# A change to a kernel

A Trainium2 kernel in raw Bass. Each change is traced through the code before it is run; then its result is given, and at the end why.

## The inputs

From the reference program:

~~~python
D_MODEL = 1024
BATCH = 1
SEQ = 256
DEPTH = 2
CHUNK = 64
Q_BLOCK = 128
N_A_LAYERS = DEPTH // 2
N_B_LAYERS = DEPTH - N_A_LAYERS
SSM_GROUP = 16
SSM_GROUPS = D_MODEL // SSM_GROUP
SSM_STATE = 64
DT_MIN = 0.001
DT_MAX = 0.1
N_HEADS = 16
QK_NOPE_DIM = 64
QK_ROPE_DIM = 32
V_HEAD_DIM = 64
Q_LORA_RANK = 256
KV_LORA_RANK = 256
ROPE_THETA = 10000.0
ATTN_SCALE = 1.0 / math.sqrt(QK_NOPE_DIM + QK_ROPE_DIM)
D_FF = ((8 * D_MODEL + 3 * 256 - 1) // (3 * 256)) * 256
EPS = 1e-6
DEPTH_2 = 1
N_META = 16
BLOCK_Q = 128
META_PAD = BLOCK_Q - N_META
ATTN_HEADS = 8
HEAD_DIM = 64
ATTN_WIDTH = ATTN_HEADS * HEAD_DIM
CONV_GROUPS = 8
CONV_WIDTH = 512
CONV_K = 3
D_FF_2 = 2816
NORM_EPS = 1e-6
IN_SPLITS = (ATTN_WIDTH, ATTN_WIDTH, ATTN_WIDTH, ATTN_HEADS,
             CONV_WIDTH, CONV_WIDTH, CONV_WIDTH, D_MODEL, D_MODEL)
IN_COLS = ATTN_WIDTH * 3 + ATTN_HEADS + CONV_WIDTH * 3 + D_MODEL * 2
_drawn_inputs = setup_inputs
def setup_inputs(seed=0):
    out = dict(first_inputs(seed))
    for name, value in second_inputs(seed + 1).items():
        if name != "x":
            out[name + "_2"] = value
    return out
def setup_inputs(seed=0):
    import zlib
    import numpy as np
    out = dict(_drawn_inputs(seed))
    spreads = {}
    factors = {'norm1_g': 8.0,
     'norm2_g': 4.294,
     's5_lam_re': 200.0,
     's5_log_dt': 2.708,
     's5_b_re': 3.537,
     's5_b_im': 3.44,
     's5_c_re': 3.438,
     's5_c_im': 3.49,
     's5_b_glu': 8.0,
     'kv_ada_b': 6.524,
     'kv_norm_g': 8.0,
     'kv_a_norm_g': 8.0,
     'k_nope_norm_g': 8.0,
     'k_rope_norm_g': 8.0,
     'mla_q_norm_g': 8.0,
     'mla_q_nope_norm_g': 8.0,
     'mla_q_rope_norm_g': 8.0,
     'b_forget_2': 95.088,
     'g_ffn2_post_2': 16.714,
     'meta_tokens_2': 6.545,
     'g_ffn1_pre_2': 8.0,
     'g_ffn1_post_2': 8.0,
     'g_mix_pre_2': 4.634,
     'g_mix_post_2': 7.512,
     'g_ffn2_pre_2': 3.071}
    for name, (base, spread) in spreads.items():
        noise = np.random.default_rng([zlib.crc32(name.encode()), seed]).standard_normal(out[name].shape)
        drawn = base * np.exp(spread * noise) if base else spread * noise
        out[name] = __import__('jax').numpy.asarray(drawn.astype(out[name].dtype))
    for name, factor in factors.items():
        out[name] = (out[name] * factor).astype(out[name].dtype)
    return out
~~~

## The kernel

This version passes the check below. Parts that the changes do not touch are left out, as marked.

~~~python
import math
import numpy as np
import concourse.bass as bass
from concourse import mybir
from contextlib import ExitStack
D = 1024
SEQ = 256
NMETA = 16
TALL = SEQ + NMETA
F = 2816
P = 128
KT = D // P
FT = F // P
EPS = 1e-6
HEADS1, NOPE, ROPE, VDIM = 16, 64, 32, 64
QK1 = NOPE + ROPE
HEADS2, DH2 = 8, 64
GROUPS, GCH, NST = 64, 16, 64
PAIRS = GROUPS // 2
CW = 512
SCALE1 = 1.0 / math.sqrt(QK1)
SCALE2 = DH2 ** -0.5
QT2 = ((128, 128), (128, 256), (16, 272))
NEG = -1e30
MAGIC = 1.5 * 2.0 ** 23
MAGIC14 = 1.5 * 2.0 ** 9
TWO_PI = 2.0 * math.pi
# ... lines 28 to 30 left out
PI_IN = 3.1415925
SLOTS = 4
SLOTF = KT * 288
DOWN_K = (0, 6, 12, 17, 22)
C_ID, C_ONE1024, C_ONE256, C_BLK, C_ROT, C_TRI, C_MASK, C_T = 0, 128, 256, 384, 512, 640, 768, 1152
C_INV, C_EPS, C_HPI, C_ONE, C_SEL, C_MAGIC, C_END = 1408, 1409, 1410, 1411, 1412, 1413, 1414
# ... lines 37 to 60 left out
VROWS = [("ada_b", 96), ("kv_ada_b", 16), ("norm1_g", 16), ("norm2_g", 16), ("s5_d", 8), ("s5_b_glu", 8),
         ("kv_norm_g", 8), ("kv_a_norm_g", 2), ("mla_q_norm_g", 2), ("g_ffn1_pre_2", 8), ("g_ffn1_post_2", 8),
         ("g_mix_pre_2", 8), ("g_mix_post_2", 8), ("g_ffn2_pre_2", 8), ("g_ffn2_post_2", 8), ("conv_w_2", 12)]
VAT, _n = {}, 0
for _name, _rows in VROWS:
    VAT[_name] = _n
# ... lines 67 to 69 left out
def build(nc, A, out):
    fp32, i32, f32r = mybir.dt.float32, mybir.dt.int32, mybir.dt.float32r
    ALU, ACT, AX = mybir.AluOpType, mybir.ActivationFunctionType, mybir.AxisListType
    MUL, ADD, SUB = ALU.mult, ALU.add, ALU.subtract
    ctx = ExitStack()
    with ctx:
        def sb(name, shape, dt=fp32):
            return ctx.enter_context(nc.sbuf_tensor(name, shape, dt))
        def sem(name):
            return ctx.enter_context(nc.semaphore(name))
        X = sb("X", [P, KT, TALL])
        SQ = sb("SQ", [P, KT, TALL])
        CN = sb("CN", [P, C_END])
        VEC = sb("VEC", [P, 256])
        VROW = sb("VROW", [P, 2, P])
        MOD = sb("MOD", [P, 112])
        GS = sb("GS", [P, 5, KT])
        GH = sb("GH", [P, 3, KT])
        STD = sb("STD", [P, 512])
        RSTD = sb("RSTD", [P, TALL])
        SG = sb("SG", [P, 2, 2, TALL])
        CROW = sb("CROW", [KT, P])
        CACT = sb("CACT", [P, KT])
        SMALL = sb("SMALL", [P, 64])
        BF = sb("BF", [HEADS2, 1])
        with nc.sbuf_tensor("H", [P, KT, TALL], fp32) as H:
            pass
        HH = sb("HH", [P, KT, TALL], f32r)
        with nc.sbuf_tensor("RING", [P, SLOTS, SLOTF], fp32) as RING:
            pass
        WL = sb("WL", [P, SLOTS, SLOTF], f32r)
        with nc.sbuf_tensor("ARENA", [P, 33000], fp32) as ARENA:
            pass
        PARTS = sb("PARTS", [P, 33000], f32r)
        PS = ctx.enter_context(nc.psum_tensor("PS", [P, 8, 512], fp32))
        def arena(at, *shape, area=ARENA):
            n = 1
            for s in shape:
                n *= s
            v = area[:, at:at + n]
            if len(shape) == 2:
                v = v.rearrange("p (a b) -> p a b", b=shape[1])
            if len(shape) == 3:
                v = v.rearrange("p (a b c) -> p a b c", b=shape[1], c=shape[2])
            return v, at + n
        WH, at = arena(0, SLOTS, KT * 256, area=PARTS)
        S5_AT = at
        HL, at = arena(at, KT, TALL, area=PARTS)
        LAYER_AT = at
        TAB, at = arena(S5_AT, 6, 4, SEQ)
        COS, SIN = TAB[:, 0:3, :, :], TAB[:, 3:6, :, :]
        BT, at = arena(at, 2, KT, P)
        CT, at = arena(at, 3, KT, P)
        LAM, at = arena(at, 6, PAIRS)
        ROWS, at = arena(at, 2, 512)
        WORK = at
        PC2, at = arena(at, 8, 2, SEQ)
        PS2, at = arena(at, 8, 2, SEQ)
        ZC, at = arena(at, 4, 2, SEQ)
        ZS, at = arena(at, 4, 2, SEQ)
        assert at <= 33000
        BRAW, at = arena(WORK, 2, PAIRS, GCH)
        BD, at = arena(at, 2, PAIRS, 32)
        CRAW, at = arena(at, 2, KT, P)
        LROW, at = arena(at, 16, P)
        BTMP, at = arena(at, 2, PAIRS, GCH)
        assert at <= 33000
        XIN = SQ[:, :, :].rearrange("p a b -> p (a b)")[:, 0:2 * D].rearrange("p (a b) -> p a b", b=D)
        QH, at = arena(LAYER_AT, HEADS1, SEQ)
        KH, at = arena(at, HEADS1, SEQ)
        VT, at = arena(at, 2, HEADS1 * VDIM)
        HK, at = arena(at, KT, SEQ)
        OAH, _ = arena(at - KT * SEQ, KT, SEQ, area=PARTS)
        OAL, at = arena(at, KT, SEQ, area=PARTS)
        CKV, at = arena(at, 2, SEQ)
        QA, at = arena(at, 2, SEQ)
        KR, at = arena(at, 3, SEQ)
        COSQ, at = arena(at, SEQ)
        SINQ, at = arena(at, SEQ)
        SQH, at = arena(at, 2, 2 * SEQ)
        SDH, at = arena(at, 2, 2 * SEQ)
        ROT, at = arena(at, 2 * SEQ)
        SM1, at = arena(at, 2, 3 * P)
        PT1, at = arena(at, 2, 3 * P)
        POSF, at = arena(at, 2, SEQ)
        assert at <= 33000
        POSI, at = arena(at, SEQ)
        POSI = POSI.bitcast(i32)
        YB, at = arena(LAYER_AT, KT, TALL)
        MIX_AT = at
        HIDH, at = arena(at, FT, TALL, area=PARTS)
        HIDL, at = arena(at, FT, TALL, area=PARTS)
        assert at <= 33000
        HIDHP, HIDLP = (h.rearrange("p (j two) t -> p j two t", two=2) for h in (HIDH, HIDL))
        at = MIX_AT
        Q2, at = arena(at, 4, TALL)
        K2, at = arena(at, 4, TALL)
        V2, at = arena(at, 3, HEADS2 * DH2)
        CB, at = arena(at, 4, TALL)
        CC, at = arena(at, 4, TALL)
        CU, at = arena(at, 4, TALL + 2)
        GAT, at = arena(at, 2 * KT, TALL)
        FROW, at = arena(at, 6, TALL)
        FQ, at = arena(at, 3, HEADS2)
        O2, at = arena(at, 4, TALL)
        FB, at = arena(at, HEADS2, TALL)
        SM2, at = arena(at, 2, 3, TALL)
        PT2, at = arena(at, 2, 432)
# ... lines 178 to 182 left out
        rot = CN[:, C_ROT:C_ROT + P]
        eps, hpi, one = CN[:, C_EPS:C_EPS + 1], CN[:, C_HPI:C_HPI + 1], CN[:, C_ONE:C_ONE + 1]
        def vec(name, m):
            return VEC[:, VAT[name] + m:VAT[name] + m + 1]
        def w_view(name, *lead):
            w = A[name]
            for l in lead:
                w = w[l]
            return w.rearrange("(k p) c -> p k c", p=P)
        UNITS = []
        AT = {}
        def stream(label, view, kts, c0, c1, width):
            AT[label] = len(UNITS)
            for c in range(c0, c1, width):
                UNITS.append((view[:, kts[0]:kts[1], c:min(c + width, c1)], kts[1] - kts[0], min(width, c1 - c)))
        def stream_ffn(label, gate, g0, up, u0, down):
            AT[label] = len(UNITS)
            UNITS.extend([("ffn", label, None)] * (FT + 16))
            SPLIT.extend(range(AT[label], len(UNITS)))
            FFN[label] = (gate, g0, up, u0, down)
        FFN = {}
        SPLIT = []
# ... lines 205 to 233 left out
        SPLIT_AT = {_u: _n for _n, _u in enumerate(SPLIT)}
        def down_unit(d):
            return (DOWN_K[d % 4 + 1] - DOWN_K[d % 4]) * 256
        def width(u):
            _, a, b = UNITS[u]
            if _ != "ffn":
                return a * b
            d = u - AT[a] - 2 * (FT // 2)
            return KT * 256 if d < 0 else down_unit(d)
        def parts(u, kts, cols):
            return [w[:, u % SLOTS, 0:kts * cols].rearrange("p (k c) -> p k c", c=cols) for w in (WH, WL)]
        def slot(u, kts, cols):
            return RING[:, u % SLOTS, 0:kts * cols].rearrange("p (k c) -> p k c", c=cols)
        w_loaded = [sem(f"w_loaded{s}") for s in range(SLOTS)]
        names = """unit_done rope_used const_loaded x_loaded meta_loaded vrow_zero vrow_loaded c_loaded s5_loaded b_loaded cm_loaded pos_loaded bf_loaded
            tr_ready tr_used lam_ready lam_used bt_ready bt_used ct_ready ct_used bd_ready bd_zero cact_ready cexp_ready lrow_dve lrow_act
            b_terms scan_ready zc_ready zs_ready meta_used row_copied ada_cols turn_raw turn_sin turn_cos xt_ready res_ready norm_sq norm_stat norm_std norm_scaled h_ready
            ada_used bu_ready bu_used prod_ready v_ready z_ready y_ready ysum_ready gelu_ready sig_ready
            silu_ready hid_ready kv_sq kv_stat kv_std kv_norm kr_rot kr_done hp_proj hp_sq hp_stat hp_std hp_scaled hp_rot hp_done
            v_copied hk_scaled hk_ready s_ready s_sb smax_ready exp_ready prob_ready pt_ready pt_copied o_ready o_copied
            rope_sin rope_ang meta_ready qk_copied v2_copied f_act f_dve f_ready fb_ready fq_ready fb_copied fq_copied
            gelu_hi w_hi w_lo norm_hi hid_hi hid_lo o_hi mix_sum mix_hi s2_ready s2_sb s2_max s2_exp s2_prob pt2_ready pt2_copied o2_ready o2_copied
            c_copied u_ready conv_ready gate_ready ya_ready mix_ready mix_part out_tr out_copied stored
            dve_step act_step pool_step""".split()
        S = {n: sem(n) for n in names}
        R_INIT, R_GLU, R_FFN0, R_WO, R_FFN1, R_Y2, R_X2, R_YM, R_XM, R_Y3, R_X3 = range(11)
        NORM_IN = [R_INIT, R_GLU, R_FFN0, R_WO, R_FFN1, R_Y2, R_X2, R_YM, R_XM, R_Y3]
        STAT_BANK = [0, 4, 0, 6, 0, 0, 0, 4, 4, 0]
        N_TOK = [SEQ] * 4 + [TALL] * 6
        FFNS = ["ffn0", "ffn1", "ffn2", "ffn3"]
        FFN_H = [1, 3, 4, 6]
        FFN_OUT = [R_FFN0, R_FFN1, R_Y2, R_Y3]
        MT = FT // 2
        ADA_SHIFT1, ADA_SCALE1, ADA_GATE1, ADA_SHIFT2, ADA_SCALE2, ADA_GATE2 = range(0, 48, 8)
        KV_SHIFT, KV_SCALE = 96, 104
        SCALED = {0: 0, 1: 1, 2: 2, 3: 3, 4: 4, 6: 5, 8: 6}
        IN_PARTS = {1: 0, 3: 1, 4: 2, 6: 3, 8: 4}
        ADA_FIRST = 8
        def ada_in(kt):
            a, b = ADA_FIRST + 5 * kt // 2, ADA_FIRST + 5 * (kt + 1) // 2
            return list(range(a, b))
        assert ada_in(KT - 1)[-1] == 27 and ada_in(0)[0] == ADA_FIRST
        def x_of(n):
            if n in (5, 7, 9):
                return YB
            return X[:, :, TALL - N_TOK[n]:TALL]
        T_ONE = CN[:, C_T:C_T + SEQ]
        block = ctx.enter_context(nc.Block())
        @block.sync
        def _(sp):
            def take(u, dst, src, iteration=None, per=4):
                if u >= SLOTS:
                    sp.wait_ge(S["unit_done"], u - SLOTS + 1 if iteration is None
                               else iteration * per + (u - SLOTS + 1))
                sp.dma_start(dst, src).then_inc(w_loaded[u % SLOTS], 16)
            u = 0
            while u < len(UNITS):
# ... lines 291 to 297 left out
                def pair(j, q, i):
                    take(u + 2 * q, slot(u + 2 * q, KT, 256), gate[:, :, j + g0, :], i)
                    take(u + 2 * q + 1, slot(u + 2 * q + 1, KT, 256), up[:, :, j + up0, :], i)
# ... lines 301 to 340 left out
            def turned(kt):
                pc, ps = PC2[:, 4 * (kt % 2):4 * (kt % 2) + 4], PS2[:, 4 * (kt % 2):4 * (kt % 2) + 4]
                pool.wait_ge(S["prod_ready"], 2 * kt + 2)
                nc.gpsimd.tensor_tensor(pc[:, :, 0, :], pc[:, :, 0, :], ps[:, :, 1, :], ADD)
                nc.gpsimd.tensor_tensor(pc[:, :, 1, :], pc[:, :, 1, :], ps[:, :, 0, :], SUB).then_inc(S["v_ready"], 1)
# ... lines 346 to 355 left out
        def _(act):
            steps = [0]
            def link(ins):
                steps[0] += 1
                ins.then_inc(S["act_step"], 1)
                act.wait_ge(S["act_step"], steps[0])
            def squares(n, label=None):
                x, T = x_of(n), N_TOK[n]
                for m in range(KT):
                    if label is not None and m == KT - 2:
                        w_highs(label, 0, 1)
                    act.wait_ge(S["res_ready"], KT * NORM_IN[n] + m + 1)
                    nc.scalar.activation(SQ[:, m, 0:T], x[:, m, :], ACT.Square).then_inc(S["norm_sq"], 1)
            def std(n):
                T = N_TOK[n]
                act.wait_ge(S["norm_stat"], n + 1)
                link(nc.scalar.activation(STD[:, 0:T], PS[:, STAT_BANK[n], 0:T], ACT.Ln, bias=eps))
                nc.scalar.activation(RSTD[:, 0:T], STD[:, 0:T], ACT.Exp, scale=-0.5).then_inc(S["norm_std"], 1)
            def shift(n, col):
                for m in range(KT):
                    act.wait_ge(S["norm_scaled"], KT * SCALED[n] + m + 1)
                    nc.scalar.activation(H[:, m, 0:SEQ], H[:, m, 0:SEQ], ACT.Identity,
                                         bias=MOD[:, col + m:col + m + 1]).then_inc(S["h_ready"], 1)
            def high(n, col=None):
                T = N_TOK[n]
                for m in range(KT):
                    act.wait_ge(S["norm_scaled"], KT * SCALED[n] + m + 1)
                    if col is None:
                        ins = nc.scalar.copy(HH[:, m, 0:T], SQ[:, m, 0:T])
                    else:
                        ins = nc.scalar.activation(HH[:, m, 0:T], SQ[:, m, 0:T], ACT.Identity,
                                                   bias=MOD[:, col + m:col + m + 1])
                    ins.then_inc(S["norm_hi"], 1)
            def w_high(u, i=None, at=None):
                n = 16 * (u // SLOTS + 1)
                act.wait_ge(w_loaded[u % SLOTS], n if i is None else i * 16 + n)
                w = width(u if at is None else at)
                nc.scalar.copy(WH[:, u % SLOTS, 0:w], RING[:, u % SLOTS, 0:w]).then_inc(S["w_hi"], 1)
            def w_highs(label, *which):
                for n in which:
                    w_high(AT[label] + n)
            def silu_ffn(f):
                T, u0, base = (SEQ if f < 2 else TALL), AT[FFNS[f]], MT * f
                def pair(j, p, q, i=None):
                    act.wait_ge(S["unit_done"], j * 2 + (u0 + 2))
                    if not (isinstance(j, int) and j < 2):
                        act.wait_ge(S["hid_lo"], j + (base - 1))
                    nc.scalar.activation(SG[:, p, :, 0:T], PS[:, 4 * p:4 * p + 2, 0:T], ACT.Silu)\
                        .then_inc(S["silu_ready"], 1)
                    w_high(u0 + 2 * q + 4, i)
                    act.wait_ge(S["hid_ready"], j + (base + 1))
                    nc.scalar.copy(HIDHP[:, j, :, 0:T], SG[:, p, :, 0:T]).then_inc(S["hid_hi"], 1)
                    w_high(u0 + 2 * q + 5, i)
# ... lines 409 to 449 left out
            def row_copy(s):
                act.wait_ge(S["unit_done"], 2 * s + 2)
                if s >= 2:
                    act.wait_ge(S["ada_cols"], s - 1)
                nc.scalar.copy(ROWS[:, s % 2, :], PS[:, 4 + 2 * (s % 2), :]).then_inc(S["row_copied"], 1)
            def turn_raw(kt):
                if kt >= 3:
                    act.wait_ge(S["zs_ready"], kt - 2)
                    act.wait_ge(S["zc_ready"], kt - 2)
                m = SIN[:, kt % 3, :, :]
                for q in range(4):
                    ins = nc.scalar.activation(m[:, q, :], T_ONE, ACT.Identity, scale=LAM[:, 1, 4 * kt + q:4 * kt + q + 1],
                                               bias=CN[:, C_MAGIC:C_MAGIC + 1])
                ins.then_inc(S["turn_raw"], 1)
            def table(kt):
                act.wait_ge(S["turn_cos"], kt + 1)
                k = kt % 3
                nc.scalar.activation(SIN[:, k, :, :], COS[:, k, :, :], ACT.Sin, scale=2 * PI_IN)
                link(nc.scalar.activation(COS[:, k, :, :], COS[:, k, :, :], ACT.Abs))
                nc.scalar.activation(COS[:, k, :, :], COS[:, k, :, :], ACT.Sin, scale=-TWO_PI, bias=hpi)\
                    .then_inc(S["turn_sin"], 1)
# ... lines 471 to 497 left out
            for c in range(4):
                act.wait_ge(S["unit_done"], AT["glu"] + c + 1)
                if c >= 2:
                    act.wait_ge(S["res_ready"], KT * R_GLU + 2 * (c - 1))
                for half in range(2):
                    nc.scalar.activation(SG[:, c % 2, half, 0:SEQ], PS[:, 2 * (c % 2) + half, 0:SEQ], ACT.Sigmoid,
                                         bias=vec("s5_b_glu", 2 * c + half)).then_inc(S["sig_ready"], 1)
                if c < 2:
                    w_highs("ffn0", c)
# ... lines 507 to 512 left out
            std(2)
            act.dma_start(POSI[NOPE:QK1, :], A["positions"].broadcast_to([ROPE, SEQ])).then_inc(S["pos_loaded"], 16)
            act.wait_ge(S["rope_ang"], 1)
            nc.scalar.activation(SINQ[NOPE:QK1, :], POSF[NOPE:QK1, 0, :], ACT.Sin)
# ... lines 517 to 522 left out
            shift(2, 48 + ADA_SHIFT1)
            act.wait_ge(S["unit_done"], AT["kva"] + 1)
            for b in range(3):
                rows = P if b < 2 else QK1
                nc.scalar.activation(SQ[0:rows, b, 0:SEQ], PS[0:rows, b, 0:SEQ], ACT.Square).then_inc(S["kv_sq"], 1)
            act.wait_ge(S["unit_done"], AT["dq"] + 1)
            for b in range(3, 5):
                nc.scalar.activation(SQ[:, b, 0:SEQ], PS[:, b, 0:SEQ], ACT.Square).then_inc(S["kv_sq"], 1)
            act.wait_ge(S["kv_stat"], 1)
            nc.scalar.activation(STD[:, :], PS[:, 5, :], ACT.Ln, bias=eps)
            link(nc.scalar.activation(SDH[0:QK1, 0, 0:SEQ], PS[0:QK1, 6, 0:SEQ], ACT.Ln, bias=eps[0:QK1]))
            nc.scalar.activation(STD[:, :], STD[:, :], ACT.Exp, scale=-0.5).then_inc(S["kv_std"], 1)
            nc.scalar.activation(SDH[0:QK1, 0, 0:SEQ], SDH[0:QK1, 0, 0:SEQ], ACT.Exp, scale=-0.5).then_inc(S["kv_std"], 1)
            for s in range(17):
                if s < 16:
                    rows = NOPE if s < 8 else QK1
                    if s in (11, 15):
                        act.wait_ge(S["unit_done"], AT["uq"] + (s - 7) // 4)
                    else:
                        act.wait_ge(S["hp_proj"], s + 1 if s < 11 else s)
                    if s >= 2:
                        act.wait_ge(S["hp_stat"], s - 1)
                    nc.scalar.activation(SQH[0:rows, s % 2, :], PS[0:rows, s % 2, :], ACT.Square).then_inc(S["hp_sq"], 1)
                if s in (4, 8):
                    c = s // 4 - 1
                    act.wait_ge(S["unit_done"], AT["kvb"] + c + 1)
                    for tt in range(2):
                        nc.scalar.copy(VT[:, tt, c * 512:(c + 1) * 512], PS[:, 6 + tt, :]).then_inc(S["v_copied"], 1)
                if s >= 1:
                    s1 = s - 1
                    rows = NOPE if s1 < 8 else QK1
                    act.wait_ge(S["hp_stat"], s1 + 1)
                    if s1 >= 2:
                        act.wait_ge(S["hp_scaled"], s1 - 1)
                    if s1 == 0:
                        act.wait_ge(S["kv_norm"], 1)
                    sd = SDH[0:rows, s1 % 2, :]
                    link(nc.scalar.activation(sd, PS[0:rows, 2 + s1 % 2, :], ACT.Ln, bias=eps[0:rows]))
                    nc.scalar.activation(sd, sd, ACT.Exp, scale=-0.5).then_inc(S["hp_std"], 1)
            for h in range(HEADS1 + 2):
                if h < HEADS1:
                    act.wait_ge(S["smax_ready"], h + 1)
                    q, k = SM1[:, h % 2, 0:P], SM1[:, h % 2, P:3 * P]
                    b = 4 * (h % 2)
                    nc.scalar.activation(q, q, ACT.Exp, bias=SMALL[:, b:b + 1], accum_out=SMALL[:, b + 2:b + 3])
                    nc.scalar.activation(k, k, ACT.Exp, bias=SMALL[:, b + 1:b + 2], accum_out=SMALL[:, b + 3:b + 4])\
                        .then_inc(S["exp_ready"], 1)
                if 1 <= h <= HEADS1:
# ... lines 571 to 598 left out
            for i, (dst, label) in enumerate(((Q2, "q2"), (Q2, "q2"), (K2, "k2"), (K2, "k2"))):
                c = i % 2
                act.wait_ge(S["unit_done"], AT[label] + c + 1)
                nc.scalar.activation(dst[:, 2 * c:2 * c + 2, :], PS[:, 2 * i:2 * i + 2, 0:TALL], ACT.Copy,
                                     scale=SCALE2 if label == "q2" else 1.0).then_inc(S["qk_copied"], 1)
                w_highs("q2", 4 + i)
            act.wait_ge(S["unit_done"], AT["v2"] + 2)
            for tt, rows in enumerate((P, P, NMETA)):
                nc.scalar.copy(V2[0:rows, tt, :], PS[0:rows, tt, :]).then_inc(S["v2_copied"], 1)
            w_highs("cin", 1, 2)
            act.wait_ge(S["unit_done"], AT["f2"] + 1)
            w_highs("cin", 3)
            act.wait_ge(S["bf_loaded"], 16)
            link(nc.scalar.activation(FROW[0:HEADS2, 0, :], PS[0:HEADS2, 3, 0:TALL], ACT.Identity, bias=BF[:, :]))
            link(nc.scalar.activation(FROW[0:HEADS2, 1, :], FROW[0:HEADS2, 0, :], ACT.Abs))
            link(nc.scalar.activation(FROW[0:HEADS2, 2, :], FROW[0:HEADS2, 1, :], ACT.Exp, scale=-1.0))
            nc.scalar.activation(FROW[0:HEADS2, 3, :], FROW[0:HEADS2, 2, :], ACT.Ln, bias=one[0:HEADS2]).then_inc(S["f_act"], 1)
            for i in range(4):
                dst = CB if i < 2 else CC
                act.wait_ge(S["unit_done"], AT["cin"] + i + 1)
                c = i % 2
                nc.scalar.copy(dst[:, 2 * c:2 * c + 2, :], PS[:, 4 + 2 * c:6 + 2 * c, 0:TALL]).then_inc(S["c_copied"], 1)
                w_highs("cin", 4 + i)
            w_highs("cin", 8, 9)
            for i in range(8):
                act.wait_ge(S["unit_done"], AT["gates"] + i + 1)
                c = i % 2
                nc.scalar.activation(GAT[:, 2 * i:2 * i + 2, :], PS[:, 2 * c:2 * c + 2, 0:TALL], ACT.Sigmoid)\
# ... lines 627 to 629 left out
            for h in range(HEADS2):
                act.wait_ge(S["fb_ready"], h + 1)
                nc.scalar.activation(FB[:, h, :], PS[:, 4 + h % 4, 0:TALL], ACT.Copy, scale=-1.0).then_inc(S["fb_copied"], 1)
            for h in range(HEADS2 + 2):
                if h < HEADS2:
# ... lines 635 to 669 left out
        def _(dve):
            steps = [0]
            def link(ins):
                steps[0] += 1
                ins.then_inc(S["dve_step"], 1)
                dve.wait_ge(S["dve_step"], steps[0])
            V = nc.vector
            def rstd(n):
                dve.wait_ge(S["norm_std"], n + 1)
            def scaled(n, gains, dst, done):
                x, T = x_of(n), N_TOK[n]
                for m in range(KT):
                    V.scalar_tensor_tensor(dst[:, m, 0:T], x[:, m, :], gains[:, m:m + 1], RSTD[:, 0:T], MUL, MUL)\
                        .then_inc(S[done], 1)
# ... lines 684 to 699 left out
            def w_low(u, i=None, at=None):
                n = SPLIT_AT[u] + 1
                dve.wait_ge(S["w_hi"], n if i is None else i * 4 + n)
                w = width(u if at is None else at)
                V.tensor_tensor(WL[:, u % SLOTS, 0:w], RING[:, u % SLOTS, 0:w], WH[:, u % SLOTS, 0:w].bitcast(fp32), SUB)\
                    .then_inc(S["w_lo"], 1)
            def w_lows(label, *which):
                for n in which:
                    w_low(AT[label] + n)
            def ffn(f):
                T, u0, base = (SEQ if f < 2 else TALL), AT[FFNS[f]], MT * f
                def pair(j, p, q, i=None):
                    dve.wait_ge(S["silu_ready"], j + (base + 1))
                    V.tensor_tensor(SG[:, p, :, 0:T], SG[:, p, :, 0:T], PS[:, 4 * p + 2:4 * p + 4, 0:T], MUL)\
                        .then_inc(S["hid_ready"], 1)
                    w_low(u0 + 2 * q + 4, i)
                    dve.wait_ge(S["hid_hi"], j + (base + 1))
                    V.tensor_tensor(HIDLP[:, j, :, 0:T], SG[:, p, :, 0:T], HIDHP[:, j, :, 0:T].bitcast(fp32), SUB)\
                        .then_inc(S["hid_lo"], 1)
                    w_low(u0 + 2 * q + 5, i)
# ... lines 720 to 745 left out
            def post(n, k, units=None):
                rstd(n)
                for m in range(KT):
                    ins = V.scalar_tensor_tensor(YB[:, m, :], YB[:, m, :], GH[:, k, m:m + 1], RSTD[:, :], MUL, MUL)
                link(ins)
                for m in range(KT):
                    V.tensor_tensor(X[:, m, :], X[:, m, :], YB[:, m, :], ADD).then_inc(S["res_ready"], 1)
                if units is not None:
                    w_lows(*units)
# ... lines 755 to 757 left out
            L = [LROW[0:PAIRS, r, :] for r in range(16)]
            dt = LROW[0:PAIRS, 3, 0:2].unsqueeze(2).broadcast_to([PAIRS, 2, NST])
            def by_dt(r):
                return LROW[0:PAIRS, r, :].rearrange("p (g n) -> p g n", g=2)
# ... lines 762 to 790 left out
            def modulation(c0, c1):
                link(V.tensor_tensor(MOD[:, c0:c1], PS[:, 7, c0:c1], VEC[:, c0:c1], ADD))
            def gain(k, col, g):
                return V.scalar_tensor_tensor(GS[:, k, :], MOD[:, col:col + KT], 1.0, VEC[:, g:g + KT], ADD, MUL)
# ... lines 795 to 801 left out
            def turns(kt):
                m, f = SIN[:, kt % 3, :, :], COS[:, kt % 3, :, :]
                lam = [[LAM[:, k, 4 * kt + q:4 * kt + q + 1] for q in range(4)] for k in range(4)]
                dve.wait_ge(S["turn_raw"], kt + 1)
                link(V.tensor_scalar(m, m, MAGIC, None, SUB))
                for q in range(4):
                    ins = V.scalar_tensor_tensor(f[:, q, :], T_ONE, lam[2][q], m[:, q, :], MUL, SUB)
                link(ins)
                for q in range(4):
                    ins = V.scalar_tensor_tensor(f[:, q, :], T_ONE, lam[3][q], f[:, q, :], MUL, ADD)
                link(ins)
                V.tensor_scalar(f, f, 0.5, -0.5, ALU.min, ALU.max).then_inc(S["turn_cos"], 1)
# ... lines 814 to 835 left out
            def turned_in(kt):
                dve.wait_ge(S["turn_sin"], kt + 1)
                dve.wait_ge(S["bu_ready"], kt + 1)
                if kt >= 2:
                    dve.wait_ge(S["zs_ready"], kt - 1)
                    dve.wait_ge(S["zc_ready"], kt - 1)
                bu = PS[:, 0:4, :].rearrange("p q (a t) -> p q a t", a=2)
                for tab, dst in ((COS, PC2), (SIN, PS2)):
                    t = tab[:, kt % 3, :, :].unsqueeze(2).broadcast_to([P, 4, 2, SEQ])
                    V.tensor_tensor(dst[:, 4 * (kt % 2):4 * (kt % 2) + 4], bu, t, MUL).then_inc(S["prod_ready"], 1)
            def y_sum(kt):
                dve.wait_ge(S["y_ready"], kt + 1)
                V.scalar_tensor_tensor(H[:, kt, 0:SEQ], H[:, kt, 0:SEQ], vec("s5_d", kt), PS[:, 5, 0:SEQ], MUL, ADD)\
                    .then_inc(S["ysum_ready"], 1)
# ... lines 850 to 896 left out
            R = slice(NOPE, QK1)
# ... lines 898 to 907 left out
            scaled(2, GS[:, 2, :], H, "norm_scaled")
            dve.wait_ge(S["kv_std"], 2)
            for i in range(2):
                V.scalar_tensor_tensor(CKV[:, i, :], PS[:, i, 0:SEQ], vec("kv_a_norm_g", i), STD[:, 0:SEQ], MUL, MUL)
                V.scalar_tensor_tensor(QA[:, i, :], PS[:, 3 + i, 0:SEQ], vec("mla_q_norm_g", i), STD[:, SEQ:], MUL, MUL)
            V.scalar_tensor_tensor(KR[0:QK1, 0, :], PS[0:QK1, 2, 0:SEQ], VEC[0:QK1, VAT["k96"]:VAT["k96"] + 1],
                                   SDH[0:QK1, 0, 0:SEQ], MUL, MUL).then_inc(S["kv_norm"], 1)
            dve.wait_ge(S["rope_sin"], 1)
            dve.wait_ge(S["kr_rot"], 1)
            V.tensor_tensor(KR[R, 1, :], PS[R, 7, 0:SEQ], SINQ[R, :], MUL)
            link(V.tensor_tensor(KR[R, 2, :], KR[R, 0, :], COSQ[R, :], MUL))
            link(V.tensor_tensor(KR[R, 1, :], KR[R, 1, :], KR[R, 2, :], ADD))
            V.tensor_copy(KH[R, :, :], KR[R, 1, :].unsqueeze(1).broadcast_to([ROPE, HEADS1, SEQ])).then_inc(S["kr_done"], 1)
            def two(ap):
                return ap.rearrange("p a t -> p (a t)")
            for s in range(17):
                if s < 16:
                    rows, dst, g = (NOPE, KH, VAT["k96"]) if s < 8 else (QK1, QH, VAT["q96"])
                    h = 2 * (s % 8)
                    dve.wait_ge(S["hp_std"], s + 1)
                    sd = SDH[0:rows, s % 2, :]
                    V.scalar_tensor_tensor(two(dst[0:rows, h:h + 2, :]), PS[0:rows, s % 2, :], VEC[0:rows, g:g + 1], sd, MUL, MUL)\
                        .then_inc(S["hp_scaled"], 1)
                if s >= 9:
                    s1 = s - 9
                    dve.wait_ge(S["hp_rot"], s1 + 1)
                    q = QH[R, 2 * s1:2 * s1 + 2, :]
                    sin, cos = (t[R, :].unsqueeze(1).broadcast_to([ROPE, 2, SEQ]) for t in (SINQ, COSQ))
                    V.tensor_tensor(ROT[R, :].rearrange("p (a t) -> p a t", a=2),
                                    PS[R, 4 + s1 % 2, :].rearrange("p (a t) -> p a t", a=2), sin, MUL).then_inc(S["rope_used"], 1)
                    link(V.tensor_tensor(q, q, cos, MUL))
                    V.tensor_tensor(two(q), two(q), ROT[R, :], ADD).then_inc(S["hp_done"], 1)
                    dve.wait_ge(S["hp_done"], s1 + 1)
            def heads_low(k):
                dve.wait_ge(S["o_hi"], k + 1)
                V.tensor_tensor(OAL[:, k, :], PS[:, 4 + k % 2, 0:SEQ], OAH[:, k, :].bitcast(fp32), SUB).then_inc(S["o_copied"], 1)
            for h in range(HEADS1 + 1):
                if h < HEADS1:
                    dve.wait_ge(S["s_ready"], h + 1)
                    if h >= 2:
                        dve.wait_ge(S["pt_ready"], h - 1)
                    v, b = SM1[:, h % 2, :], 4 * (h % 2)
# ... lines 950 to 952 left out
                    V.reduce_max(SMALL[:, b:b + 1], v[:, 0:P], AX.X, negate=True)
                    V.reduce_max(SMALL[:, b + 1:b + 2], v[:, P:], AX.X, negate=True).then_inc(S["smax_ready"], 1)
                if h >= 1:
                    g = h - 1
# ... lines 957 to 966 left out
            for m in range(KT):
                if m % 2 == 0:
                    dve.wait_ge(S["unit_done"], AT["wo"] + m // 2 + 1)
                V.scalar_tensor_tensor(X[:, m, NMETA:], PS[:, (6 + m) % 8, 0:SEQ], MOD[:, 48 + ADA_GATE1 + m:49 + ADA_GATE1 + m],
                                       X[:, m, NMETA:], MUL, ADD).then_inc(S["res_ready"], 1)
                if m == 1:
                    w_lows("ffn1", 0, 1)
# ... lines 974 to 977 left out
            def gains(name):
                return VEC[:, VAT[name]:VAT[name] + KT]
# ... lines 980 to 988 left out
            V.tensor_tensor_scan(FROW[0:HEADS2, 5, :], one[0:HEADS2].broadcast_to([HEADS2, TALL]), FROW[0:HEADS2, 4, :],
                                 0.0, MUL, ADD).then_inc(S["f_ready"], 1)
            link(V.memset(CU[:, :, 0:2], 0.0))
            w_lows("cin", 4, 5, 6, 7)
            for c in range(2):
                dve.wait_ge(S["c_copied"], 4)
                dve.wait_ge(S["unit_done"], AT["cin"] + 4 + c + 1)
                V.tensor_tensor(CU[:, 2 * c:2 * c + 2, 2:], CC[:, 2 * c:2 * c + 2, :], PS[:, 4 + 2 * c:6 + 2 * c, 0:TALL], MUL)\
                    .then_inc(S["u_ready"], 1)
# ... lines 998 to 1071 left out
        def _(pe):
            def mm(o, lhsT, rhs, start, stop):
                return nc.tensor.matmul(o, lhsT, rhs, start=start, stop=stop)
            def loaded(u, i=None):
                n = 16 * (u // SLOTS + 1)
                pe.wait_ge(w_loaded[u % SLOTS], n if i is None else i * 16 + n)
            def stat(n):
                T = N_TOK[n]
                for m in range(KT):
                    pe.wait_ge(S["norm_sq"], KT * n + m + 1)
                    ins = mm(PS[:, STAT_BANK[n], 0:T], ones1024, SQ[:, m, 0:T], m == 0, m == KT - 1)
                ins.then_inc(S["norm_stat"], 1)
            def linear(u, banks, src, T, first=None, k0=0):
                loaded(u)
                _, kts, cols = UNITS[u]
                w = slot(u, kts, cols)
                for t, b in enumerate(banks):
                    for k in range(kts):
                        if first is not None and t == 0:
                            pe.wait_ge(S[first[0]], first[1] + k + 1)
                        ins = mm(PS[:, b, 0:T], w[:, k, t * P:(t + 1) * P], src[:, k, 0:T], k == 0, k == kts - 1)
                ins.then_inc(S["unit_done"], 1)
            def split(u, i=None, per=4):
                n = SPLIT_AT[u] + 1
                pe.wait_ge(S["w_lo"], n if i is None else i * per + n)
            def mm3(o, w, x, start, stop):
                (wh, wl), (xh, xl) = w, x
                mm(o, wl, xh, start, False)
                mm(o, wh, xh, False, False)
                return mm(o, wh, xl, False, stop)
            def linear3(u, banks, src, T, first=None):
                split(u)
                _, kts, cols = UNITS[u]
                w = parts(u, kts, cols)
                for t, b in enumerate(banks):
                    for k in range(kts):
                        if first is not None and t == 0:
                            pe.wait_ge(S[first[0]], first[1] + k + 1)
                        ins = mm3(PS[:, b, 0:T], [v[:, k, t * P:(t + 1) * P] for v in w], [v[:, k, 0:T] for v in src],
                                  k == 0, k == kts - 1)
                ins.then_inc(S["unit_done"], 1)
            def ada_rows(s):
                if s >= 2:
                    pe.wait_ge(S["row_copied"], s - 1)
                for h in range(2):
                    u = 2 * s + h
                    loaded(u)
                    w = slot(u, KT, 256)
                    for k in range(KT):
                        g = slice(32 * (k % 4), 32 * (k % 4) + 32)
                        ins = mm(PS[g, 4 + 2 * (s % 2), h * 256:(h + 1) * 256], CACT[:, k:k + 1].broadcast_to([P, 32]), w[:, k, :], k < 4, k >= 4)
                    ins.then_inc(S["unit_done"], 1)
            def ada_cols(s):
                pe.wait_ge(S["row_copied"], s + 1)
                if s >= 4:
                    pe.wait_ge(S["ada_used"], 1)
                for m in range(4):
                    ins = mm(PS[:, 7, 4 * s + m:4 * s + m + 1], ROWS[:, s % 2, m * P:(m + 1) * P], CN[:, C_SEL:C_SEL + 1], True, True)
                ins.then_inc(S["ada_cols"], 1)
# ... lines 1131 to 1221 left out
            def b_u(kt):
                pe.wait_ge(S["h_ready"], kt + 1)
                if kt == 0:
                    pe.wait_ge(S["bt_used"], 1)
                else:
                    pe.wait_ge(S["prod_ready"], 2 * kt)
                for a in range(2):
                    for q in range(4):
                        rows = slice(32 * q, 32 * q + 32)
                        ins = mm(PS[:, q, a * SEQ:(a + 1) * SEQ], BT[rows, a, kt, :], H[rows, kt, 0:SEQ], True, True)
                ins.then_inc(S["bu_ready"], 1)
            def y_of(kt):
                pe.wait_ge(S["zc_ready"], kt + 1)
                pe.wait_ge(S["zs_ready"], kt + 1)
                if kt >= 1:
                    pe.wait_ge(S["ysum_ready"], kt)
                terms = ((0, ZC, 0), (1, ZS, 1), (2, ZS, 0), (2, ZC, 1))
                for n, (c, z, a) in enumerate(terms):
                    for q in range(4):
                        rows = slice(32 * q, 32 * q + 32)
                        ins = mm(PS[rows, 5, 0:SEQ], CT[:, c, kt, rows], z[:, q, a, :], n == 0, n == 3)
                ins.then_inc(S["y_ready"], 1)
# ... lines 1244 to 1272 left out
            for b, (c0, n) in enumerate(((0, P), (P, P), (192, QK1))):
                for k in range(KT):
# ... lines 1275 to 1278 left out
                    ins = mm(PS[0:n, b, 0:SEQ], w[:, k, c0:c0 + n], HK[:, k, :], k == 0, k == KT - 1)
            ins.then_inc(S["unit_done"], 1)
            linear(AT["dq"], [3, 4], H, SEQ, first=("h_ready", KT * 2))
            pe.wait_ge(S["kv_sq"], 5)
            for i, (b, c0) in enumerate(((0, 0), (3, SEQ))):
                for k in range(2):
                    mm(PS[:, 5, c0:c0 + SEQ], ones256, SQ[:, b + k, 0:SEQ], k == 0, k == 1)
            mm(PS[0:QK1, 6, 0:SEQ], blk[0:QK1, 0:QK1], SQ[0:QK1, 2, 0:SEQ], True, True).then_inc(S["kv_stat"], 1)
            pe.wait_ge(S["kv_norm"], 1)
            mm(PS[0:QK1, 7, 0:SEQ], rot[0:QK1, 0:QK1], KR[0:QK1, 0, :], True, True).then_inc(S["kr_rot"], 1)
            def project(s):
                c, i = s // 4, s % 4
                kv = c < 2
                u = AT["kvb"] + c if kv else AT["uq"] + c - 2
                if i == 0:
                    loaded(u)
                cols, per, rows, src = (1024, 128, NOPE, CKV) if kv else (768, QK1, QK1, QA)
                w = slot(u, 2, cols)
                if s >= 2:
                    pe.wait_ge(S["hp_scaled"], s - 1)
                for j in range(2):
                    c0 = (2 * i + j) * per
                    for k in range(2):
                        ins = mm(PS[0:rows, s % 2, j * SEQ:(j + 1) * SEQ], w[:, k, c0:c0 + rows], src[:, k, :], k == 0, k == 1)
                if kv and i == 3:
                    ins.then_inc(S["hp_proj"], 1)
                    heads = w.rearrange("p k (h c) -> p k h c", c=128)
                    if c == 0:
                        pe.wait_ge(S["kr_done"], 1)
                    else:
                        pe.wait_ge(S["v_copied"], 2)
                    for tt in range(2):
                        for k in range(2):
                            ins = mm(PS[:, 6 + tt, :], CKV[:, k, tt * P:(tt + 1) * P], heads[:, k, :, NOPE:], k == 0, k == 1)
                    ins.then_inc(S["unit_done"], 1)
                elif i == 3:
                    ins.then_inc(S["unit_done"], 1)
                else:
                    ins.then_inc(S["hp_proj"], 1)
            def mean_square(s):
                rows = NOPE if s < 8 else QK1
                pe.wait_ge(S["hp_sq"], s + 1)
                if s >= 2:
                    pe.wait_ge(S["hp_std"], s - 1)
                mm(PS[0:rows, 2 + s % 2, :], blk[0:rows, 0:rows], SQH[0:rows, s % 2, :], True, True).then_inc(S["hp_stat"], 1)
            for s in range(18):
                if s < 16:
                    project(s)
                if 1 <= s <= 16:
                    mean_square(s - 1)
                if s >= 10:
                    s1 = s - 10
                    pe.wait_ge(S["hp_scaled"], 8 + s1 + 1)
                    if s1 >= 2:
                        pe.wait_ge(S["rope_used"], s1 - 1)
                    mm(PS[0:QK1, 4 + s1 % 2, :], rot[0:QK1, 0:QK1], QH[0:QK1, 2 * s1:2 * s1 + 2, :].rearrange("p a t -> p (a t)"),
                       True, True).then_inc(S["hp_rot"], 1)
            pe.wait_ge(S["hp_done"], 8)
            pe.wait_ge(S["v_copied"], 4)
            for h in range(HEADS1 + 2):
                if h < HEADS1:
                    if h >= 2:
                        pe.wait_ge(S["s_sb"], h - 1)
                    mm(PS[:, h % 2, 0:P], QH[0:QK1, h, 0:P], KH[0:QK1, h, 0:P], True, True)
                    mm(PS[:, h % 2, P:3 * P], QH[0:QK1, h, P:], KH[0:QK1, h, :], True, True).then_inc(S["s_ready"], 1)
                if 1 <= h <= HEADS1:
                    g = h - 1
# ... lines 1346 to 1351 left out
                if h >= 2:
# ... lines 1353 to 1358 left out
                    mm(PS[r, o, 0:SEQ], VT[:, 0, g * VDIM:(g + 1) * VDIM], PT1[:, g % 2, 0:SEQ], True, False)
                    mm(PS[r, o, P:SEQ], VT[:, 1, g * VDIM:(g + 1) * VDIM], PT1[:, g % 2, SEQ:], False, True).then_inc(S["o_ready"], 1)
            for c in range(4):
                linear3(AT["wo"] + c, [(6 + 2 * c) % 8, (7 + 2 * c) % 8], (OAH, OAL), SEQ, first=("o_copied", 0) if c == 0 else None)
# ... lines 1363 to 1372 left out
            for c in range(2):
# ... lines 1374 to 1376 left out
                for tt, (t0, n) in enumerate(tokens):
                    for k in range(KT):
                        ins = mm3(PS[0:n, tt, c * 256:(c + 1) * 256], [v[:, k, t0:t0 + n] for v in (HH, HL)],
                                  [v[:, k, :] for v in w], k == 0, k == KT - 1)
                ins.then_inc(S["unit_done"], 1)
            u = AT["f2"]
            split(u)
            w = parts(u, KT, HEADS2)
            for k in range(KT):
                ins = mm3(PS[0:HEADS2, 3, 0:TALL], [v[:, k, :] for v in w], [v[:, k, :] for v in (HH, HL)], k == 0, k == KT - 1)
            ins.then_inc(S["unit_done"], 1)
            pe.wait_ge(S["qk_copied"], 4)
            for i in range(6):
# ... lines 1390 to 1412 left out
            for h in range(HEADS2 + 2):
                if h < HEADS2:
# ... lines 1415 to 1419 left out
                    mm(PS[:, 2 * p, P:3 * P], Q2[r, m, P:2 * P], K2[r, m, 0:2 * P], True, True)
                    mm(PS[0:NMETA, 2 * p + 1, 0:TALL], Q2[r, m, 2 * P:], K2[r, m, :], True, True).then_inc(S["s2_ready"], 1)
                if 1 <= h <= HEADS2:
                    g = h - 1
# ... lines 1424 to 1467 left out
_INS = ["x", "c", "positions", "ada_w", "ada_b", "norm1_g", "norm2_g", "ffn_w_gate", "ffn_w_up", "ffn_w_down",
# ... lines 1469 to 1474 left out
def kernel(**inputs):
# ... lines 1476 to 1480 left out
    def give(name, a):
        a = np.ascontiguousarray(a)
        arrays[f"in_{name}"] = a
        aps[name] = nc.dram_tensor(f"in_{name}", a.shape, _mybir.dt.from_np(a.dtype), kind="ExternalInput").ap()
# ... lines 1485 to 1487 left out
    out = nc.dram_tensor("out", (1, SEQ, D), _mybir.dt.float32, kind="ExternalOutput").ap()
# ... lines 1489 to 1491 left out
~~~

## The check

Each version is built for the chip and then run in the instruction-level simulator with its race detector on. The run must end, and the outputs must be finite and agree with the reference within bounds. A version can fail by a data race, a semaphore race, a deadlock, NaN or inf, wrong values, a read of memory that it has not written, or a refusal by the build. The simulator fills memory that was never written with NaN and refuses most reads of bytes that still belong to an earlier tile. The race detector takes semaphore waits and drains, with what follows from them, as order. Queue order serves between TensorE's matmuls and transposes, except in the row-tile case below; on another engine it does not order a compute instruction's write after an earlier compute instruction's read, whatever the distance. It also counts as data races, when nothing orders them, two engines on one PSUM bank and 32-partition quadrant, reads included; two matmuls from different row tiles of one tiling mode into one bank and quadrant; and two Pool instructions in which different Q7 cores both read or both write the same 16 partitions, the cores being counted from each operand's start partition. A wait on an engine's compute instruction covers its earlier compute instructions. Most reads of SBUF or PSUM bytes last written under another tensor's name are refused, padding included.

## Change 1, to the kernel above

~~~diff
--- before.py
+++ after.py
@@ -114,6 +114,7 @@
             return v, at + n
         WH, at = arena(0, SLOTS, KT * 256, area=PARTS)
         S5_AT = at
+        SDH, _ = arena(0, HEADS1, 2 * SEQ)
         HL, at = arena(at, KT, TALL, area=PARTS)
         LAYER_AT = at
         TAB, at = arena(S5_AT, 6, 4, SEQ)
@@ -147,7 +148,6 @@
         COSQ, at = arena(at, SEQ)
         SINQ, at = arena(at, SEQ)
         SQH, at = arena(at, 2, 2 * SEQ)
-        SDH, at = arena(at, 2, 2 * SEQ)
         ROT, at = arena(at, 2 * SEQ)
         SM1, at = arena(at, 2, 3 * P)
         PT1, at = arena(at, 2, 3 * P)
@@ -249,7 +249,7 @@
             tr_ready tr_used lam_ready lam_used bt_ready bt_used ct_ready ct_used bd_ready bd_zero cact_ready cexp_ready lrow_dve lrow_act
             b_terms scan_ready zc_ready zs_ready meta_used row_copied ada_cols turn_raw turn_sin turn_cos xt_ready res_ready norm_sq norm_stat norm_std norm_scaled h_ready
             ada_used bu_ready bu_used prod_ready v_ready z_ready y_ready ysum_ready gelu_ready sig_ready
-            silu_ready hid_ready kv_sq kv_stat kv_std kv_norm kr_rot kr_done hp_proj hp_sq hp_stat hp_std hp_scaled hp_rot hp_done
+            silu_ready hid_ready kv_sq kv_stat kv_std kv_norm kr_rot kr_done hp_proj hp_sq hp_stat hp_ln hp_raw hp_std hp_scaled hp_rot hp_done
             v_copied hk_scaled hk_ready s_ready s_sb smax_ready exp_ready prob_ready pt_ready pt_copied o_ready o_copied
             rope_sin rope_ang meta_ready qk_copied v2_copied f_act f_dve f_ready fb_ready fq_ready fb_copied fq_copied
             gelu_hi w_hi w_lo norm_hi hid_hi hid_lo o_hi mix_sum mix_hi s2_ready s2_sb s2_max s2_exp s2_prob pt2_ready pt2_copied o2_ready o2_copied
@@ -536,13 +536,12 @@
             for s in range(17):
                 if s < 16:
                     rows = NOPE if s < 8 else QK1
-                    if s in (11, 15):
-                        act.wait_ge(S["unit_done"], AT["uq"] + (s - 7) // 4)
-                    else:
-                        act.wait_ge(S["hp_proj"], s + 1 if s < 11 else s)
+                    act.wait_ge(S["hp_raw"], s + 1)
                     if s >= 2:
                         act.wait_ge(S["hp_stat"], s - 1)
-                    nc.scalar.activation(SQH[0:rows, s % 2, :], PS[0:rows, s % 2, :], ACT.Square).then_inc(S["hp_sq"], 1)
+                    h = 2 * (s % 8)
+                    raw = (KH if s < 8 else QH)[0:rows, h:h + 2, :].rearrange("p a t -> p (a t)")
+                    nc.scalar.activation(SQH[0:rows, s % 2, :], raw, ACT.Square).then_inc(S["hp_sq"], 1)
                 if s in (4, 8):
                     c = s // 4 - 1
                     act.wait_ge(S["unit_done"], AT["kvb"] + c + 1)
@@ -552,13 +551,13 @@
                     s1 = s - 1
                     rows = NOPE if s1 < 8 else QK1
                     act.wait_ge(S["hp_stat"], s1 + 1)
-                    if s1 >= 2:
-                        act.wait_ge(S["hp_scaled"], s1 - 1)
                     if s1 == 0:
                         act.wait_ge(S["kv_norm"], 1)
-                    sd = SDH[0:rows, s1 % 2, :]
-                    link(nc.scalar.activation(sd, PS[0:rows, 2 + s1 % 2, :], ACT.Ln, bias=eps[0:rows]))
-                    nc.scalar.activation(sd, sd, ACT.Exp, scale=-0.5).then_inc(S["hp_std"], 1)
+                    nc.scalar.activation(SDH[0:rows, s1, :], PS[0:rows, 2 + s1 % 2, :], ACT.Ln, bias=eps[0:rows]).then_inc(S["hp_ln"], 1)
+                    if s1 % 4 == 3:
+                        sd = SDH[0:rows, s1 - 3:s1 + 1, :]
+                        act.wait_ge(S["hp_ln"], s1 + 1)
+                        nc.scalar.activation(sd, sd, ACT.Exp, scale=-0.5).then_inc(S["hp_std"], 1)
             for h in range(HEADS1 + 2):
                 if h < HEADS1:
                     act.wait_ge(S["smax_ready"], h + 1)
@@ -920,24 +919,34 @@
             V.tensor_copy(KH[R, :, :], KR[R, 1, :].unsqueeze(1).broadcast_to([ROPE, HEADS1, SEQ])).then_inc(S["kr_done"], 1)
             def two(ap):
                 return ap.rearrange("p a t -> p (a t)")
-            for s in range(17):
+            def pair_of(s):
+                dst, g = (KH, VAT["k96"]) if s < 8 else (QH, VAT["q96"])
+                rows = NOPE if s < 8 else QK1
+                h = 2 * (s % 8)
+                return rows, two(dst[0:rows, h:h + 2, :]), g
+            for s in range(18):
                 if s < 16:
-                    rows, dst, g = (NOPE, KH, VAT["k96"]) if s < 8 else (QK1, QH, VAT["q96"])
-                    h = 2 * (s % 8)
-                    dve.wait_ge(S["hp_std"], s + 1)
-                    sd = SDH[0:rows, s % 2, :]
-                    V.scalar_tensor_tensor(two(dst[0:rows, h:h + 2, :]), PS[0:rows, s % 2, :], VEC[0:rows, g:g + 1], sd, MUL, MUL)\
-                        .then_inc(S["hp_scaled"], 1)
-                if s >= 9:
-                    s1 = s - 9
-                    dve.wait_ge(S["hp_rot"], s1 + 1)
-                    q = QH[R, 2 * s1:2 * s1 + 2, :]
-                    sin, cos = (t[R, :].unsqueeze(1).broadcast_to([ROPE, 2, SEQ]) for t in (SINQ, COSQ))
-                    V.tensor_tensor(ROT[R, :].rearrange("p (a t) -> p a t", a=2),
-                                    PS[R, 4 + s1 % 2, :].rearrange("p (a t) -> p a t", a=2), sin, MUL).then_inc(S["rope_used"], 1)
-                    link(V.tensor_tensor(q, q, cos, MUL))
-                    V.tensor_tensor(two(q), two(q), ROT[R, :], ADD).then_inc(S["hp_done"], 1)
-                    dve.wait_ge(S["hp_done"], s1 + 1)
+                    rows, v, _ = pair_of(s)
+                    if s in (11, 15):
+                        dve.wait_ge(S["unit_done"], AT["uq"] + (s - 7) // 4)
+                    else:
+                        dve.wait_ge(S["hp_proj"], s + 1 if s < 11 else s)
+                    V.tensor_copy(v, PS[0:rows, s % 2, :]).then_inc(S["hp_raw"], 1)
+                if s % 4 == 1 and s >= 5:
+                    dve.wait_ge(S["hp_std"], s // 4)
+                    dve.wait_ge(S["hp_raw"], s - 1)
+                    for s1 in range(s - 5, s - 1):
+                        rows, v, g = pair_of(s1)
+                        V.scalar_tensor_tensor(v, v, VEC[0:rows, g:g + 1], SDH[0:rows, s1, :], MUL, MUL).then_inc(S["hp_scaled"], 1)
+            for s1 in range(8):
+                dve.wait_ge(S["hp_rot"], s1 + 1)
+                q = QH[R, 2 * s1:2 * s1 + 2, :]
+                sin, cos = (t[R, :].unsqueeze(1).broadcast_to([ROPE, 2, SEQ]) for t in (SINQ, COSQ))
+                V.tensor_tensor(ROT[R, :].rearrange("p (a t) -> p a t", a=2),
+                                PS[R, 4 + s1 % 2, :].rearrange("p (a t) -> p a t", a=2), sin, MUL).then_inc(S["rope_used"], 1)
+                link(V.tensor_tensor(q, q, cos, MUL))
+                V.tensor_tensor(two(q), two(q), ROT[R, :], ADD).then_inc(S["hp_done"], 1)
+                dve.wait_ge(S["hp_done"], s1 + 1)
             def heads_low(k):
                 dve.wait_ge(S["o_hi"], k + 1)
                 V.tensor_tensor(OAL[:, k, :], PS[:, 4 + k % 2, 0:SEQ], OAH[:, k, :].bitcast(fp32), SUB).then_inc(S["o_copied"], 1)
@@ -1295,7 +1304,7 @@
                 cols, per, rows, src = (1024, 128, NOPE, CKV) if kv else (768, QK1, QK1, QA)
                 w = slot(u, 2, cols)
                 if s >= 2:
-                    pe.wait_ge(S["hp_scaled"], s - 1)
+                    pe.wait_ge(S["hp_raw"], s - 1)
                 for j in range(2):
                     c0 = (2 * i + j) * per
                     for k in range(2):
@@ -1319,20 +1328,19 @@
                 rows = NOPE if s < 8 else QK1
                 pe.wait_ge(S["hp_sq"], s + 1)
                 if s >= 2:
-                    pe.wait_ge(S["hp_std"], s - 1)
+                    pe.wait_ge(S["hp_ln"], s - 1)
                 mm(PS[0:rows, 2 + s % 2, :], blk[0:rows, 0:rows], SQH[0:rows, s % 2, :], True, True).then_inc(S["hp_stat"], 1)
-            for s in range(18):
+            for s in range(17):
                 if s < 16:
                     project(s)
-                if 1 <= s <= 16:
+                if s >= 1:
                     mean_square(s - 1)
-                if s >= 10:
-                    s1 = s - 10
-                    pe.wait_ge(S["hp_scaled"], 8 + s1 + 1)
-                    if s1 >= 2:
-                        pe.wait_ge(S["rope_used"], s1 - 1)
-                    mm(PS[0:QK1, 4 + s1 % 2, :], rot[0:QK1, 0:QK1], QH[0:QK1, 2 * s1:2 * s1 + 2, :].rearrange("p a t -> p (a t)"),
-                       True, True).then_inc(S["hp_rot"], 1)
+            for s1 in range(8):
+                pe.wait_ge(S["hp_scaled"], 8 + s1 + 1)
+                if s1 >= 2:
+                    pe.wait_ge(S["rope_used"], s1 - 1)
+                mm(PS[0:QK1, 4 + s1 % 2, :], rot[0:QK1, 0:QK1], QH[0:QK1, 2 * s1:2 * s1 + 2, :].rearrange("p a t -> p (a t)"),
+                   True, True).then_inc(S["hp_rot"], 1)
             pe.wait_ge(S["hp_done"], 8)
             pe.wait_ge(S["v_copied"], 4)
             for h in range(HEADS1 + 2):
~~~

### Trace

1. The hunks, in order.
- Hunk 1: `SDH, _ = arena(0, HEADS1, 2 * SEQ)`, a view [P, 16, 512] of `ARENA` at offset 0.
- Hunk 2: the old `SDH` [P, 2, 512] leaves the layer area; `ROT`, `SM1`, `PT1`, `POSF`, `POSI` move down 1024 elements.
- Hunk 3: new semaphores `hp_ln`, `hp_raw`.
- Hunk 4: ScalarE squares `KH`/`QH` into `SQH` after `hp_raw`, no longer PSUM banks 0/1.
- Hunk 5: ScalarE writes Ln of banks 2/3 into `SDH[:, s1]`; one Exp per four slots; the `hp_scaled` wait goes.
- Hunk 6: VectorE copies banks 0/1 into `KH`/`QH`, scales in place in fours; the rope loop follows (banks 4/5, `ROT`).
- Hunk 7: `project` waits on `hp_raw`.
- Hunk 8: `mean_square` waits on `hp_ln`; the rot matmuls move after the loop.

2. Placement of `SDH`. It holds 16 × 512 = 8192 elements, [0, 8192). `WH` is `SLOTS` × `KT * 256` = 4 × 2048 = 8192 elements of `PARTS` at the same offset. `ARENA` is released by `pass` and `PARTS`, of the same size, is allocated next; `HIDHP`-style views and `OAH` over `HK` rely on this aliasing. So `SDH` lies exactly on `WH` and ends where `HL` begins. No new space is taken.

3. Is each `SDH` read preceded by a write under the `ARENA` name? Slot 0, rows 0:96, columns 0:256: Ln writes, `link`, Exp reads, VectorE reads after `kv_std` 2. In the loop, Ln writes `SDH[0:rows, s1, :]` whole. Exp groups are 0-3, 4-7 (64 rows) and 8-11, 12-15 (96 rows); rows do not change within a group. Every byte read was written just before.

4. Does the first `SDH` write follow the last ffn0 readers of `WH` (TensorE matmuls, VectorE `w_low`)? The Ln waits `kv_stat` 1, a later TensorE instruction, which covers earlier matmuls. Each of those matmuls waited `split(u)` on `w_lo`, so the `w_low` reads come before. `ffn` and `silu_ffn` are partly left out; the printed waits give the order.

5. Does live `WH` data get overwritten? `linear3(AT["wo"] + c, ...)` reads `WH` slots. In ScalarE's printed lines from `std(2)` through the `s` loop no `w_high` appears except possibly in lines 517 to 522; the highs for "wo" may stand there or in 571 to 598, both left out. `kva`, `dq`, `kvb`, `uq` use `slot`, that is `RING`, which aliases `WL`, not `WH`. Since `take` waits `unit_done` u−3, the wo units cannot load until the `kvb`/`uq` units four places earlier finish. The first wo unit shares its slot with kvb 0 if the order is kvb0, kvb1, uq0, uq1, wo0; that unit finishes only inside the `s` loop, so a `w_high` for it before the loop on ScalarE would deadlock the passing code. The highs therefore come after the loop.

6. Is that later `WH` write ordered after VectorE's last `SDH` read (s1 = 15, `hp_scaled` 16)? Chain: TensorE waits `hp_scaled` 16 for the last rot, `hp_done` 8 before scores; `s_ready` → VectorE `smax_ready` → ScalarE waits `smax_ready` h+1. From h = 0 on, ScalarE is ordered behind all scalings and its own Exp (`hp_std` 4 was waited by VectorE at s = 17). Lines 571 onward lie inside or after that loop, so any `w_high` there is covered. `w_high` rewrites `WH[:, slot, 0:w]` over the width then read.

7. Progress, by hand. TensorE: project 0, project 1, ms 0, project 2, ms 1, ... project 15, ms 14, ms 15. VectorE: copy s after `hp_proj` s+1; counts: s = 0..10 increment `hp_proj` to 11 (s = 3, 7 included), s = 11 increments `unit_done`, s = 12..14 give 12..14, matching `s if s >= 11`. At s = 5 VectorE, after copy 5, waits `hp_std` 1. ScalarE issues that Exp in trip s = 4 (s1 = 3), needing `hp_raw` 5, `unit_done` kvb+1 (project 3) and `hp_stat` 4 (ms 3, after project 4, which needs `hp_raw` 3). All available. At s = 9, `hp_std` 2 comes in trip 8: needs `hp_raw` 9, project 7's V matmuls, which wait `v_copied` 2 from trip 4. At s = 13 and 17: trips 12 and 16; ms 15 waits `hp_sq` 16 and `hp_ln` 14. project 3 waits `kr_done`, which VectorE gives before the loop. No cycle.

8. In-place scaling against ScalarE's square of the same bytes. At s = 5 slots 0..3 are scaled after `hp_std` 1; that Exp follows squares 0..4 on ScalarE, and a wait covers earlier instructions. Same-engine read after the copy: `hp_raw` s−1 = 4 covers copies 0..3; at s = 17, 16 covers 12..15. The copies touch `KH` rows 0:64, the rope broadcast rows 64:96: disjoint.

9. Banks 0/1. project s waits `hp_raw` s−1, the copy of s−2, now the only reader. For s = 0, 1 the earlier readers (`CKV` from banks 0, 1) precede `kv_norm`, which TensorE waited. At s = 3 `hp_proj` is raised on the last bank-1 matmul; the V matmuls go to banks 6/7. One engine at a time remains.

10. Banks 2/3. ms s waits `hp_ln` s−1, the Ln that read the bank for s−2. Ln s1 waits `hp_stat` s1+1. `SQH` reuse keeps `hp_stat` s−1. The removed `hp_scaled` wait guarded slot reuse; each slot is now written once, slot 0 apart, which keeps `kv_norm` 1 and so follows the earlier Exp through `kv_std` 2. Exp waits `hp_ln` s1+1, covering all four Ln.

11. Rope. Rot s1 waits `hp_scaled` 9+s1; scalings increment in order s1 = 0..15, so this is pair 8+s1. Bank 4 and 5 earlier users precede `kv_norm`/`kv_std`; reuse waits `rope_used` s1−1. VectorE rewrites `q` after `hp_rot` s1+1, which through TensorE follows the scaling. `ROT` reuse is closed by `hp_done` s1+1. TensorE's rot 0 and 1 need VectorE's s = 13 group, rot 4.. the s = 17 group; VectorE finishes both before its rope loop, needing only ms 15, issued before any rot. Scores read `KH` after `hp_done` 8, covering all VectorE work.

12. Operands. The scaling has two SBUF tensors and a pointer, all starting at the same partition, 0, as the Trainium skill's page "VectorE: DVE Perf Modes" requires of such inputs (the same start, not partition 0 itself). Copies read one PSUM operand; Exp covers 2048 free elements. The arithmetic is unchanged. The shifted buffers: `POSI`, `POSF` now sit lower within the same layer area, still written before being read; their first writes follow ffn0, whose `HID` area they overlapped before too, through `std(2)`'s `norm_stat` wait and VectorE's lines left out.

13. Weighing. No fault follows from printed lines. The riskiest access is `SDH` over `WH`: closed before by `act.wait_ge(S["kv_stat"], 1)` and after by `act.wait_ge(S["smax_ready"], h + 1)`, with the wo highs in unseen lines. A pass is expected.

Verdict before the run: it passes the check (chance of passing: 80 in 100).

### Result

The version passed the check.

## Why change 1 passed

A near version failed with a data race:

~~~text
PsumBankConflict: PSUM bank conflict (core 0): Activation READ(PS) and the earlier DVE READ(PS) both use PSUM bank 0, partitions 0-31, and nothing orders them: the earlier instruction is DVE instruction #383 and engine Activation is only synchronized with DVE instructions through #378.
Prior Instruction I-3061 : DVE TensorCopy wait:S[hp_proj]>=1 out=[dt.float32@ARENA_set+14464:[[33000, 64], [1, 512]]] in=[dt.float32@PS_set:[[4096, 64], [1, 512]]]  update:S[hp_raw]++1
[cut]
~~~

From that version to this one:

~~~diff
--- before.py
+++ after.py
@@ -537,11 +537,10 @@
                 if s < 16:
                     rows = NOPE if s < 8 else QK1
-                    if s in (11, 15):
-                        act.wait_ge(S["unit_done"], AT["uq"] + (s - 7) // 4)
-                    else:
-                        act.wait_ge(S["hp_proj"], s + 1 if s < 11 else s)
+                    act.wait_ge(S["hp_raw"], s + 1)
                     if s >= 2:
                         act.wait_ge(S["hp_stat"], s - 1)
-                    nc.scalar.activation(SQH[0:rows, s % 2, :], PS[0:rows, s % 2, :], ACT.Square).then_inc(S["hp_sq"], 1)
+                    h = 2 * (s % 8)
+                    raw = (KH if s < 8 else QH)[0:rows, h:h + 2, :].rearrange("p a t -> p (a t)")
+                    nc.scalar.activation(SQH[0:rows, s % 2, :], raw, ACT.Square).then_inc(S["hp_sq"], 1)
                 if s in (4, 8):
                     c = s // 4 - 1
~~~

The weak place is PSUM banks 0/1. The change adds `V.tensor_copy(v, PS[0:rows, s % 2, :])`, released by the projection's own count (`hp_proj` or `unit_done`). The near version left ScalarE's Square reading `PS[0:rows, s % 2, :]` on those same counts, so both engines started on one increment with nothing between them. I-3061 is that copy for s = 0: it waits `hp_proj`>=1, and offset 14464 = 8192 + 2176 + 4096 is `KH`, 64 rows by 512. The later Activation read is the Square of s = 0: #378, five VectorE instructions before the copy, is the one that raises `kv_norm`, which TensorE waits on before project 0, while the Square of s = 2 waits `hp_proj` 3, which follows `hp_raw` 1 and so the copy.

The rule comes from the check and the message: two engines on one bank and quadrant need an order, reads included. The Trainium skill, "PSUM — Partial Sum Buffer", agrees: ScalarE and VectorE reads of one bank and quadrant raise a collision error and mostly return wrong data. A chip run is not run.

In the original kernel the Square also read the bank, but VectorE read it only after `hp_std`, which follows the Square on ScalarE. This version squares `raw` from `KH`/`QH` in SBUF after `act.wait_ge(S["hp_raw"], s + 1)`. VectorE is then the only reader, and `pe.wait_ge(S["hp_raw"], s - 1)` holds the next write back.

The trace in hindsight. The forecast was right. Step 9 decided it ("now the only reader"), though step 13 ranked `SDH` over `WH` as the riskiest access.

Step 10, "each slot is now written once", is false: Ln writes it, then Exp rewrites it in place after `hp_ln`.

Step 12, "whose `HID` area they overlapped before too", is false: `HIDH`/`HIDL` span [12544, 24512). `POSF` and `POSI` sat at [31104, 31872), over `ZS`, and now sit at [30080, 30848), over `ZC`.

Steps 4, 5, 6 and 12 rested on left-out lines; step 5 guessed the unit order. The pass settles those doubts for the simulator only.

To carry over. When a change adds a second engine reading a PSUM bank, list every reader of that bank and quadrant and check that a wait orders them; two readers released by the same matmul increment are unordered. If one reader moves to the SBUF copy, check that it waits on the copy and that the next matmul into the bank does too.
